# A change to a kernel

A Trainium2 kernel in raw Bass. Each change is traced through the code before it is run; then its result is given, and at the end why.

## The inputs

From the reference program:

~~~python
D_MODEL = 1024
BATCH = 1
SEQ = 512
DEPTH = 1
CTX_LEN = 256
GRID_W = 64
HEAD_DIM = 128
N_Q_HEADS = D_MODEL // HEAD_DIM
N_KV_HEADS = N_Q_HEADS // 4
GQA_GROUP = N_Q_HEADS // N_KV_HEADS
ROPE_AXIS_DIM = HEAD_DIM // 2
ROPE_THETA = 10000.0
Q_BLOCK = 128
CONV_DIM = D_MODEL
CONV_WIDTH = 31
PEER_HEADS = 8
PEER_N_KEYS = 128
PEER_EXPERTS = PEER_N_KEYS * PEER_N_KEYS
PEER_TOPK = 16
PEER_KEY_DIM = 256
PEER_HALF = PEER_KEY_DIM // 2
PEER_CHUNK = 128
N_MOD = 6
EPS = 1e-6
Q_W = N_Q_HEADS * HEAD_DIM
KV_W = N_KV_HEADS * HEAD_DIM
IN_SPLITS = (Q_W, Q_W + KV_W, Q_W + 2 * KV_W, Q_W + 2 * KV_W + 2 * CONV_DIM, Q_W + 2 * KV_W + 2 * CONV_DIM + D_MODEL)
IN_W = IN_SPLITS[-1] + D_MODEL
DEPTH_2 = 2
CHUNK = 64
CONV_CH = 512
CONV_WIDTH_2 = 3
GLA_HEADS = 4
GLA_DK = 64
GLA_DV = 128
GLA_KW = GLA_HEADS * GLA_DK
GLA_VW = GLA_HEADS * GLA_DV
GATE_RANK = 16
GATE_NORMALIZER = 16.0
GATE_LOG_MIN = -1.0
MIX_WIDTH = CONV_CH + GLA_VW
D_FF = 2816
N_EXPERTS = 8
TOP_K = 2
def setup_inputs(seed=0):
    out = dict(first_inputs(seed))
    for name, value in second_inputs(seed + 1).items():
        if name != "x":
            out[name + "_2"] = value
    return out
def setup_inputs(seed=0):
    import zlib
    import numpy as np
    out = dict(_drawn_inputs(seed))
    spreads = {}
    factors = {'ctx': 3.351,
     'b_mod': 2.731,
     'q_norm_g': 8.0,
     'k_norm_g': 8.0,
     'conv_b': 7.305,
     'conv_ln_b': 8.0,
     'gk_b_2': 8.0,
     'gla_norm_w_2': 8.0}
    for name, (base, spread) in spreads.items():
        noise = np.random.default_rng([zlib.crc32(name.encode()), seed]).standard_normal(out[name].shape)
        drawn = base * np.exp(spread * noise) if base else spread * noise
        out[name] = __import__('jax').numpy.asarray(drawn.astype(out[name].dtype))
    for name, factor in factors.items():
        out[name] = (out[name] * factor).astype(out[name].dtype)
    return out
~~~

## The kernel

This version passes the check below. Parts that the changes do not touch are left out, as marked.

~~~python
from contextlib import ExitStack, contextmanager
import numpy as np
import concourse.bass as bass
from concourse import mybir
F32 = mybir.dt.float32
U32 = mybir.dt.uint32
I32 = mybir.dt.int32
F32R = mybir.dt.float32r
ACT = mybir.ActivationFunctionType
ALU = mybir.AluOpType
AX = mybir.AxisListType
ds = bass.ds
P = 128
D = 1024
KT = D // P
T = 512
TT = T // P
# ... lines 18 to 28 left out
GH, GDK, GDV, GCH = 4, 64, 128, 64
NCH = T // GCH
CONV2 = 4
TAPS2 = 3
FF = 2816
FT = FF // P
NE = 8
EPS, LN_EPS = 1e-6, 1e-5
ALPHA = 4.0 ** 0.25
SLOTS = 4
# ... lines 39 to 47 left out
ROWS = 20
# ... lines 49 to 61 left out
VECTORS = {}
def _vector_columns():
    at = 0
# ... lines 65 to 70 left out
        VECTORS[name] = (at, width)
# ... lines 72 to 76 left out
    at = 0
# ... lines 78 to 85 left out
        self.sem, self.base = sem, 0
    def at(self, n):
        return self.base + n
    def close(self, n):
        self.base += n
# ... lines 91 to 97 left out
class Program:
# ... lines 99 to 103 left out
        self.used = 0
    def sb(self, name, shape, dt=F32, scope=None):
        return (scope or self.ctx).enter_context(self.nc.sbuf_tensor(name, shape, dt))
    def ps(self, name, shape, dt=F32):
        return self.ctx.enter_context(self.nc.psum_tensor(name, shape, dt))
    def sig(self, name):
        if name not in self.signals:
            self.signals[name] = Signal(self.ctx.enter_context(self.nc.semaphore(name)))
        return self.signals[name]
    def vec(self, name, i=0, n=1):
        at, _ = VECTORS[name]
        return self.vectors[:, ds(at + i, n)]
    def const(self, name, rows=P, a=0, b=None):
        at, w = CONSTS[name]
        return self.consts[0:rows, at + a:at + (w if b is None else b)]
# ... lines 119 to 148 left out
    def slabs(self, pe, first, n, product, every=1):
# ... lines 150 to 184 left out
    def round_slab(self, act, s, base, i):
        rounded = self.sig("slab_rounded")
        act.wait_ge(self.landed[(base + i) % SLOTS], 16 * ((base + i) // SLOTS + 1))
        if i >= 2:
            act.wait_ge(self.slab_used, base + i - 1)
        act.activation(s.high[:, i % 2, :], self.ring[(base + i) % SLOTS][:, 0:D], ACT.Copy).then_inc(rounded.sem, 1)
    def split_slabs(self, pool, s, base, n):
        rounded, split = self.sig("slab_rounded"), self.sig("slab_split")
        for i in range(n):
            pool.wait_ge(rounded.sem, rounded.at(i + 1))
            pool.tensor_tensor(s.low[:, i % 2, :], self.ring[(base + i) % SLOTS][:, 0:D], s.high[:, i % 2, :].bitcast(F32),
                               ALU.subtract).then_inc(split.sem, 1)
    def round_source(self, act, s, src):
        rounded = self.sig("h_rounded")
        for k in range(KT):
            act.activation(s.hhigh[:, k, :], src[:, k, :], ACT.Copy).then_inc(rounded.sem, 1)
    def split_source(self, dve, s, src):
        rounded, split = self.sig("h_rounded"), self.sig("h_split")
        for k in range(KT):
            dve.wait_ge(rounded.sem, rounded.at(k + 1))
            dve.tensor_tensor(s.hlow[:, k, :], src[:, k, :], s.hhigh[:, k, :].bitcast(F32), ALU.subtract).then_inc(split.sem, 1)
    def fine(self, pe, s, offset=0, source=None, ready=0):
        split, h_split = self.sig("slab_split"), self.sig("h_split")
        hhigh, hlow = (s.hhigh, s.hlow) if source is None else source
# ... lines 209 to 219 left out
    def close_split(self, slabs, sources=1):
# ... lines 221 to 228 left out
    def normalise(self, src, width, eps, outs, centre=False, also=None, averages=True):
        nc, squares = self.nc, self.squares
        squared, summed, rooted, inverted = (self.sig(n) for n in ("squared", "summed", "rooted", "inverted"))
        centred, averaged, scaled, normed = (self.sig(n) for n in ("centred", "averaged", "scaled", "normed"))
        total = self.side[:, 0, 0:width]
        mean = self.side[:, 1, 0:width]
        root, inv = self.stat[:, 0, 0:width], self.stat[:, 1, 0:width]
        ones = self.const("ones")
# ... lines 237 to 274 left out
            def _(pe):
                if centre and averages:
                    for k in range(KT):
                        mm = pe.matmul(mean, ones, src[:, k, 0:width], start=k == 0, stop=k == KT - 1)
                    mm.then_inc(averaged.sem, 1)
                if also is not None:
                    also[1](pe)
                for k in range(KT):
                    pe.wait_ge(squared.sem, squared.at(k + 1))
                    mm = pe.matmul(total, ones, squares[:, k, 0:width], start=k == 0, stop=k == KT - 1)
                mm.then_inc(summed.sem, 1)
# ... lines 286 to 294 left out
    def norm_act(self, act, s, eps, scale, bias):
        squared, summed, rooted, centred = (self.sig(n) for n in ("squared", "summed", "rooted", "centred"))
        scaled, normed, rounded = (self.sig(n) for n in ("scaled", "normed", "h_rounded"))
# ... lines 298 to 300 left out
        act.wait_ge(summed.sem, summed.at(1))
        act.activation(self.stat[:, 0, :], self.side[:, 0, :], ACT.Sqrt, bias=self.eps[eps], scale=1.0 / D).then_inc(rooted.sem, 1)
        for k in range(KT):
            act.wait_ge(scaled.sem, scaled.at(k + 1))
            act.activation(self.h[:, k, :], self.x[:, k, :], ACT.Identity, scale=scale(k), bias=bias(k)).then_inc(normed.sem, 1)
            act.activation(s.hhigh[:, k, :], self.x[:, k, :], ACT.Identity, scale=scale(k), bias=bias(k)).then_inc(rounded.sem, 1)
    def norm_dve(self, dve, s, gain, bias, scale, shift):
        centred, rooted, inverted, scaled = (self.sig(n) for n in ("centred", "rooted", "inverted", "scaled"))
        normed, rounded, split, folded = (self.sig(n) for n in ("normed", "h_rounded", "h_split", "folded"))
        dve.tensor_tensor(s.fold[:, 0, :], gain, scale, ALU.mult).then_inc(folded.sem, 1)
        dve.tensor_tensor(s.fold[:, 1, :], bias, scale, ALU.mult).then_inc(folded.sem, 1)
# ... lines 312 to 315 left out
        dve.wait_ge(rooted.sem, rooted.at(1))
        dve.reciprocal(self.stat[:, 1, :], self.stat[:, 0, :]).then_inc(inverted.sem, 1)
        dve.wait_ge(inverted.sem, inverted.at(1))
        dve.wait_ge(folded.sem, folded.at(3))
        for k in range(KT + 1):
            if k < KT:
                dve.tensor_tensor(self.x[:, k, :], self.x[:, k, :], self.stat[:, 1, :], ALU.mult).then_inc(scaled.sem, 1)
            if k:
                dve.wait_ge(normed.sem, normed.at(k))
                dve.wait_ge(rounded.sem, rounded.at(k))
                dve.tensor_tensor(s.hlow[:, k - 1, :], self.h[:, k - 1, :], s.hhigh[:, k - 1, :].bitcast(F32), ALU.subtract).then_inc(split.sem, 1)
    def spin(self, pe, n):
        for _ in range(n):
            pe.matmul(self.side[:, 3, 0:2 * P], self.const("ones"), self.consts[:, 0:2 * P], start=True, stop=True)
    def norm_pe(self, pe):
        squared, summed = self.sig("squared"), self.sig("summed")
        self.spin(pe, 4)
        for k in range(KT):
            pe.wait_ge(squared.sem, squared.at(k + 1))
# ... lines 335 to 352 stand in the diff
            pe.wait_ge(self.taken, self.used + j - SLOTS + 1)
            product(j, j).then_inc(self.slab_used, 1)
    def close_norm(self):
        for name, n in (("centred", KT), ("squared", KT), ("summed", 1), ("rooted", 1), ("inverted", 1), ("scaled", KT), ("normed", KT), ("folded", 3)):
            self.sig(name).close(n)
    def fetch_row(self, eng, s, rows, columns, n):
        j = n % ROW_SLOTS
        landed, dotted = self.sig(f"row_slab_landed{j}"), self.sig("row_dotted")
        if n >= ROW_SLOTS:
            eng.wait_ge(dotted.sem, dotted.at(n - ROW_SLOTS + 1))
# ... lines 363 to 366 left out
        at = s.mring[n % ROW_SLOTS]
        dve.tensor_tensor_reduce(at, at, cond, 1.0, 0.0, ALU.mult, ALU.add, out).then_inc(dotted.sem, 1)
    def add_bias(self, dve, out, bias, n):
        dotted, biased = self.sig("row_dotted"), self.sig("mod_biased")
        dve.wait_ge(dotted.sem, dotted.at(n))
        dve.tensor_tensor(out, out, bias, ALU.add).then_inc(biased.sem, 1)
# ... lines 373 to 378 left out
    def second_gains(self, dve, layer):
        at = layer * NMOD
        self.add_bias(dve, self.mod2[:, at:at + NMOD], self.vec("ada_b", at, NMOD), NMOD)
        for n, part in enumerate((1, 2, 4, 5)):
            dve.tensor_scalar(self.cooked[:, 3 + 4 * layer + n, :], self.mod2[:, at + part * KT:at + (part + 1) * KT],
                              1.0, None, ALU.add).then_inc(self.sig("cooked").sem, 1)
    def gain_of(self, dve, row, at, name):
        cooked = self.sig("cooked")
        dve.scalar_tensor_tensor(self.cooked[:, row, :], at, 1.0, self.vec(name, 0, KT), ALU.add, ALU.mult).then_inc(cooked.sem, 1)
    def begin(self, s):
        nc, d, sig = self.nc, self.d, self.sig
        ready, loaded, arrived = sig("cond_ready"), sig("loaded"), sig("x_loaded")
        squared, summed, rooted, inverted = sig("squared"), sig("summed"), sig("rooted"), sig("inverted")
        scaled, normed, cooked, biased = sig("scaled"), sig("normed"), sig("cooked"), sig("mod_biased")
# ... lines 393 to 399 left out
        with nc.Block() as block:
            @block.sync
            def _(sp):
                self.issue(sp, MODS + SLOTS)
            @block.scalar
            def _(act):
                act.dma_start(self.vectors[:], d["vectors"]).then_inc(sig("vectors_loaded").sem, 16)
# ... lines 407 to 422 left out
                for n, (src, squares, width) in enumerate(sources):
                    for k in range(KT):
                        act.wait_ge(scaled.sem, scaled.at(KT * n + k + 1))
                        act.activation(outs[n][:, k, 0:width], squares[:, k, 0:width], ACT.Identity, scale=self.cooked[:, n, k:k + 1],
                                       bias=self.mod[:, k, n:n + 1]).then_inc(normed.sem, 1)
                act.wait_ge(sig("small_loaded").sem, sig("small_loaded").at(16))
            @block.tensor
            def _(pe):
# ... lines 431 to 436 left out
                def square_sum(n):
                    src, squares, width = sources[n]
# ... lines 439 to 450 left out
            def _(dve):
                def inverse(n):
                    src, squares, width = sources[n]
                    dve.wait_ge(rooted.sem, rooted.at(n + 1))
                    dve.reciprocal(inverses[n], roots[n]).then_inc(inverted.sem, 1)
                def products(n):
                    src, squares, width = sources[n]
# ... lines 458 to 483 left out
        side_ready, side_taken = self.sig("side_ready"), self.sig("side_taken")
        base, KV = self.used, 4
        fine, N = base + KV, 40
        added, averaged = self.sig("x_summed"), self.sig("averaged")
        with nc.Block() as block:
            @block.sync
            def _(sp):
                self.issue(sp, base + KV + N + SLOTS)
# ... lines 492 to 506 left out
                pe.matmul(self.side[:, 2, :], self.const("ones"), s.sum[:], start=True, stop=True).then_inc(averaged.sem, 1)
# ... lines 508 to 590 left out
        base = self.used
# ... lines 592 to 594 left out
        centred, squared, rooted, inverted, scaled, normed = (self.sig(n) for n in ("centred", "squared", "rooted", "inverted", "scaled", "normed"))
        root, inv, mean = self.stat[:, 0, :], self.stat[:, 1, :], self.side[:, 2, :]
        with self.nc.Block() as block:
            @block.sync
            def _(sp):
                for row, who in enumerate((0, 2)):
                    sp.dma_start(self.crow[:, row, :], self.d["cond"][:, who, :]).then_inc(second.sem, 16)
                self.issue(sp, base + KT + SLOTS)
# ... lines 603 to 621 left out
                act.wait_ge(self.sig("summed").sem, self.sig("summed").at(1))
# ... lines 623 to 649 left out
        for signal in (centred, squared, scaled, normed):
# ... lines 651 to 658 left out
    def attend(self, s):
        sig = self.sig
        squared, summed, rooted, inverted = sig("h_squared"), sig("h_summed"), sig("h_rooted"), sig("h_inverted")
        tabled, turned, products, rotated = sig("q_staged"), sig("h_turned"), sig("h_products"), sig("h_rotated")
        lined, spread, normed, ranked = sig("diagonal"), sig("side_ready"), sig("h_normed"), sig("cond_ready")
        scored, topped, biased = sig("scored"), sig("topped"), sig("biased")
        powered, inverse, probable = sig("powered"), sig("inverse"), sig("probable")
        flipped, moved_a, moved_b = sig("flipped"), sig("moved_a"), sig("moved_b")
        weighted, kept = sig("weighted"), sig("kept")
        scale = float(P) ** -0.5
        TILES = HEADS * TT
        KEYS = KV_HEADS * TT + KV_HEADS * CTX // P
        flat = lambda tile: tile.rearrange("p a n -> p (a n)")
        sums = self.side[:, 0, 0:KEYS + TILES]
# ... lines 673 to 685 left out
            def _(sp):
                sp.dma_start(self.x[:], self.d["x"]).then_inc(sig("x_again").sem, 16)
                sp.wait_ge(sig("x_again").sem, sig("x_again").at(16))
# ... lines 689 to 710 left out
                        mm = pe.transpose(flips(st // 4)[:, st % 4, :], s.p[:, n % 2, st * P:(st + 1) * P], self.const("ident"))
# ... lines 712 to 757 left out
                    act.activation(s.diag[:, c, :], self.const("ident"), ACT.Copy, scale=s.inv[:, c:c + 1]).then_inc(lined.sem, 1)
# ... lines 759 to 853 left out
        for signal in (scored, topped, biased, powered, inverse, probable, flipped, moved_a, moved_b):
# ... lines 855 to 870 left out
        base = self.used
        merged, squared, summed = self.sig("merged"), self.sig("squared"), self.sig("summed")
# ... lines 873 to 876 left out
            def _(sp):
                self.issue(sp, base + 2 * KT + SLOTS)
# ... lines 879 to 930 left out
    def flip_tiles(self, src, dst, to_natural, after=None, ahead=False):
        flipped, copied = self.sig("tiles_flipped"), self.sig("tiles_copied")
# ... lines 933 to 939 left out
                def _(sp):
                    self.issue(sp, self.used + SLOTS)
# ... lines 942 to 951 left out
                        mm = pe.transpose(at, tile, self.const("ident"))
# ... lines 953 to 970 left out
        chain, soft = self.sig("pick_chain"), self.sig("soft_chain")
# ... lines 972 to 1036 left out
        sig, d = self.sig, self.d
        row_used, coefficient = sig("row_used"), sig("coefficient")
        pe_used, lined, gelued = sig("pe_row_used"), sig("diagonal"), sig("gelued")
        soft, powered, weighted = sig("soft_chain"), sig("w_powered"), sig("h_inverted")
        keyed, scored, staged = sig("keys_loaded"), sig("key_scored"), sig("key_staged")
        rooted, inverted, scaled, normed = sig("rooted"), sig("inverted"), sig("scaled"), sig("normed")
        flipped, y_copied, y_flipped, y_added = sig("tiles_flipped"), sig("row_added"), sig("x_flipped"), sig("merged")
        y_squared, y_summed, y_rooted, y_scaled = sig("h_squared"), sig("h_summed"), sig("h_rooted"), sig("h_normed")
        summed, chain, post = sig("summed"), sig("pick_chain"), sig("residual_chain")
        landed = [sig(f"row_landed{j}") for j in range(ROWS)]
        base, n = self.used, 2 * PH
# ... lines 1048 to 1051 left out
        sums, y_turned, total = flat(self.side[:, 0:2, :]), self.side[:, 2:4, :], self.side[:, 2, 0:P]
# ... lines 1053 to 1068 left out
            def _(sp):
                sp.dma_start(s.keys, d["keys"]).then_inc(keyed.sem, 16)
                self.issue(sp, base + n + SLOTS)
# ... lines 1072 to 1172 left out
                def line(g, j):
                    number = PTOP * g + j
                    if number >= DIAGS:
                        act.wait_ge(pe_used.sem, pe_used.at(number - DIAGS + 1))
                    act.activation(s.diag[:, number % DIAGS, :], self.const("ident"), ACT.Copy, scale=s.coef[:, g % 2, j:j + 1]).then_inc(lined.sem, 1)
# ... lines 1178 to 1302 left out
        for j, signal in enumerate(landed):
            signal.close(16 * len([row for row in consumer if row % ROWS == j]))
        for signal in (row_used, pe_used, lined):
            signal.close(PTOP * HEADS_ALL)
        for signal in (coefficient, gelued, soft, powered, weighted):
# ... lines 1308 to 1317 left out
        for signal in (flipped, y_copied, y_flipped, y_squared, y_summed, y_rooted, y_scaled):
# ... lines 1319 to 1322 left out
    def mix_in(self, s, layer, gain=None, bias=None, gains=None, biases=None, scale=None, shift=None):
        base = self.used
        sig = self.sig
        chain, low, gate, split = sig("mix_chain"), sig("low"), sig("decay"), sig("slab_split")
        N, QK, V = 24, 16, 20
        with self.nc.Block() as block:
            @block.sync
            def _(sp):
                self.issue(sp, base + N + SLOTS)
# ... lines 1332 to 1361 left out
            def _(pool):
                self.split_slabs(pool, s, base, N)
# ... lines 1364 to 1408 left out
            def _(dve):
# ... lines 1410 to 1431 left out
                dve.wait_ge(gate.sem, gate.at(2))
                dve.scalar_tensor_tensor(s.b[:], s.z[:], -1.0, s.z[:], ALU.mult, ALU.max).then_inc(gate.sem, 1)
                dve.wait_ge(gate.sem, gate.at(5))
# ... lines 1435 to 1439 left out
                dve.tensor_tensor(s.z[:].rearrange("p a (n c) -> p (a n) c", c=GCH),
                                          chunks[:, :, GCH - 1:GCH].to_broadcast([P, 2 * NCH, GCH]), chunks, ALU.subtract).then_inc(gate.sem, 1)
                dve.wait_ge(self.taken, base + 16)
                dve.wait_ge(gate.sem, gate.at(9))
                step(dve.scalar_tensor_tensor(s.qk[:, 0:2, :], s.qk[:, 0:2, :], float(GDK) ** -0.5, s.eb[:], ALU.mult, ALU.mult))
                step(dve.tensor_tensor(s.enb[:], s.enb[:], s.qk[:, 2:4, :], ALU.mult))
                step(dve.tensor_tensor(s.kout[:], s.z[:], s.qk[:, 2:4, :], ALU.mult))
                s.steps = n[0]
        chain.close(s.steps)
        low.close(3)
        gate.close(9)
        self.close_split(N)
# ... lines 1452 to 1469 stand in the diff
                    mm.then_inc(flipped.sem, 1)
                for h in range(GH):
                    pe.wait_ge(masked.sem, masked.at(h + 1))
                    for t in range(TT):
                        at = slice(t * P, (t + 1) * P)
# ... lines 1475 to 1512 stand in the diff
                    dve.wait_ge(flipped.sem, flipped.at(p + 1))
                    for r in range(2):
                        dve.tensor_scalar(s.kon[:, r, p, :], self.side[:, p, :], half[:, r:r + 1], None, ALU.mult).then_inc(parted.sem, 1)
# ... lines 1516 to 1601 stand in the diff
    def dense_up(self, s, gain, bias, gains, biases, scale, shift):
        base = self.used
        made, halved, done = self.sig("hidden_made"), self.sig("hidden_rounded"), self.sig("hidden_split")
        N = 2 * FT
        with self.nc.Block() as block:
            @block.sync
            def _(sp):
                self.issue(sp, base + N + SLOTS)
            @block.tensor
            def _(pe):
                self.norm_pe(pe)
                self.fine_pair(pe, s)
                self.fine_rest(pe, s)
                self.slabs(pe, SLOTS, N - SLOTS, self.fine(pe, s, SLOTS, ready=None))
            @block.gpsimd
            def _(pool):
                self.split_slabs(pool, s, base, N)
            @block.scalar
            def _(act):
                def high(f):
                    act.wait_ge(made.sem, made.at(f + 1))
                    act.activation(s.hidden[0][:, f, :], s.ab[2 * (f % 2)], ACT.Copy).then_inc(halved.sem, 1)
# ... lines 1624 to 1626 left out
                for i in range(N):
                    f, part = divmod(i, 2)
                    act.wait_ge(self.slab_used, base + i + 1)
# ... lines 1630 to 1633 left out
                    act.activation(s.ab[2 * (f % 2) + part], self.bank[:, i % SLOTS, :], ACT.Copy if part else ACT.Silu).then_inc(self.taken, 1)
# ... lines 1635 to 1640 left out
            def _(dve):
                def low(f):
                    dve.wait_ge(halved.sem, halved.at(f + 1))
                    dve.tensor_tensor(s.hidden[1][f], s.ab[2 * (f % 2)], s.hidden[0][:, f, :].bitcast(F32), ALU.subtract).then_inc(done.sem, 1)
                self.norm_dve(dve, s, gains, biases, scale, shift)
                for f in range(FT):
                    dve.wait_ge(self.taken, base + 2 * f + 2)
                    dve.tensor_tensor(s.ab[2 * (f % 2)], s.ab[2 * (f % 2)], s.ab[2 * (f % 2) + 1], ALU.mult).then_inc(made.sem, 1)
                    low(f)
        for signal in (made, halved, done):
# ... lines 1651 to 1654 left out
    def dense_down(self, s, gain):
        base, N, WIDTH = self.used, 2 * KT, HALF_FT * P
        columns = list(range(NMOD, 2 * NMOD))
        each = NMOD // KT
        chain, rounded, split = self.sig("residual_chain"), self.sig("slab_rounded"), self.sig("slab_split")
        second, ready = self.sig("second_cond"), self.sig("cond_ready")
        x_summed, averaged = self.sig("x_summed"), self.sig("averaged")
        with self.nc.Block() as block:
            @block.sync
            def _(sp):
                sp.dma_start(self.crow[:, 1, :], self.d["cond"][:, 2, :]).then_inc(second.sem, 16)
                self.issue(sp, base + N + SLOTS)
# ... lines 1667 to 1680 left out
                pe.matmul(self.side[:, 1, :], self.const("ones"), s.sum[:], start=True, stop=True).then_inc(averaged.sem, 1)
            @block.gpsimd
            def _(pool):
                for i in range(N):
                    pool.wait_ge(rounded.sem, rounded.at(i + 1))
                    pool.tensor_tensor(s.low[:, i % 2, :], self.ring[(base + i) % SLOTS][:, 0:WIDTH], s.high[:, i % 2, :].bitcast(F32),
                                       ALU.subtract).then_inc(split.sem, 1)
            @block.scalar
            def _(act):
                def round_slab(i):
                    act.wait_ge(self.landed[(base + i) % SLOTS], 16 * ((base + i) // SLOTS + 1))
                    if i >= 2:
                        act.wait_ge(self.slab_used, base + i - 1)
                    act.activation(s.high[:, i % 2, :], self.ring[(base + i) % SLOTS][:, 0:WIDTH], ACT.Copy).then_inc(rounded.sem, 1)
# ... lines 1695 to 1736 left out
        sig, d = self.sig, self.d
        centred, squared, summed, rooted = sig("centred"), sig("squared"), sig("summed"), sig("rooted")
        inverted, scaled, normed = sig("inverted"), sig("scaled"), sig("normed")
        flipped, copied, stored = sig("tiles_flipped"), sig("tiles_copied"), sig("tokens_stored")
        routed, member, ranked, chain = sig("routed"), sig("member"), sig("ranked"), sig("route_chain")
        weights, numbered, marked, placed = sig("route_exp"), sig("numbered"), sig("places_marked"), sig("slots_placed")
        at = 2 * KT * 16
        FLIPS = TT * KT // 4
        total, mean = self.side[:, 0, :], self.side[:, 1, :]
        root, inv = self.stat[:, 0, :], self.stat[:, 1, :]
# ... lines 1747 to 1749 left out
            def _(sp):
                for t in range(TT):
                    sp.wait_ge(copied.sem, copied.at(TT + t + 1))
                    sp.dma_start(s.tokens[t * P:(t + 1) * P, :], s.hn[:, t, :]).then_inc(stored.sem, 16)
                sp.wait_ge(stored.sem, stored.at(16 * TT))
# ... lines 1755 to 1909 left out
            def _(pool):
                pool.iota(s.token[:], pattern=[[0, TOP2], [P, TT]], base=0, channel_multiplier=1).then_inc(numbered.sem, 1)
# ... lines 1912 to 1930 left out
        sig, d = self.sig, self.d
        used, gathered, numbered = sig("moe_used"), sig("slots_gathered"), sig("slots_numbered")
        flipped, x_rounded, ready = sig("x_flipped"), sig("x_rounded"), sig("x_ready")
# ... lines 1934 to 1962 left out
            def _(sp):
                def slabs(of, column):
                    e = sp.value_load(s.owner[0:1, ds(column, 1)], min_val=0, max_val=NE - 1)
                    for i in range(MOE_SLABS):
                        sp.wait_ge(split.sem, split.at(MOE_SLABS * of["step"] + i + 1))
                        if i == s.kept_over:
                            sp.wait_ge(x_kept.sem, x_kept.at(16 * TT))
                        sp.dma_start(s.wring[i % MOE_SLOTS], weights[ds(e * MOE_SLABS + i, 1)].rearrange("a p n -> (a p) n")
                                     ).then_inc(landed[i % MOE_SLOTS].sem, 16)
                with sp.Fori(0, DOUBLES) as i:
                    slabs(single(i), i + DOUBLES)
                    slabs(double(i), i)
                for j in range(TAILS):
                    slabs(tail(j), 2 * DOUBLES + j)
# ... lines 1977 to 2074 left out
                def round_slab(step, i):
                    act.wait_ge(landed[i % MOE_SLOTS].sem, landed[i % MOE_SLOTS].at(16 * (PER * step + i // MOE_SLOTS + 1)))
                    act.wait_ge(used.sem, used.at(MOE_SLABS * step + i + 1))
                    act.activation(s.high[:, i % ROUNDED, :], s.wring[i % MOE_SLOTS], ACT.Copy).then_inc(rounded.sem, 1)
# ... lines 2079 to 2207 left out
            def _(sp):
                sp.dma_start(s.xn, s.kept_x.rearrange("(t p) n -> p t n", p=P)).then_inc(back.sem, 16)
                sp.dma_start(s.last, self.d["last"]).then_inc(loaded.sem, 16)
                for t in range(TT):
                    sp.wait_ge(scaled.sem, scaled.at(t + 1))
                    sp.dma_start(self.d["out"][t * P:(t + 1) * P, :], s.y[:, t, :]).then_inc(done.sem, 16)
                sp.wait_ge(done.sem, done.at(16 * TT))
            @block.gpsimd
            def _(pool):
                for t in range(TT):
                    for c in range(TOP2):
                        j = c * TT + t
                        pool.indirect_dma_start(out=s.rows[:, j, :], out_offset=None, in_=s.slots_y,
                                                in_offset=bass.IndirectOffsetOnAxis(ap=s.slot[:, j:j + 1], axis=0)).then_inc(rows[j].sem, 16)
            @block.tensor
            def _(pe):
                for k in range(KT):
                    pe.wait_ge(lined.sem, lined.at(k + 1))
                    mm = pe.matmul(gain[:, k * P:(k + 1) * P], self.const("ones"), s.diag[:, k, :], start=True, stop=True)
                mm.then_inc(spread.sem, 1)
# ... lines 2228 to 2284 left out
    def build(self):
        nc, d = self.nc, self.d
        with self.ctx:
# ... lines 2288 to 2313 left out
                def _(dve):
                    dve.memset(eps[:, 0:1], EPS)
                    dve.memset(eps[:, 1:2], LN_EPS)
                    dve.memset(eps[:, 2:3], 1.0)
# ... lines 2318 to 2419 left out
            for layer in range(2):
                with ExitStack() as scope:
# ... lines 2422 to 2431 left out
                    with ExitStack() as inner:
# ... lines 2433 to 2437 left out
                        s.hhigh = self.over(f"mix_hhigh{layer}", self.squares, [P, KT, T])
                        s.hlow = self.sb(f"mix_hlow{layer}", [P, KT, T], F32R, scope=inner)
                        s.high = self.sb(f"mix_high{layer}", [P, 2, D], F32R, scope=inner)
                        s.low = self.sb(f"mix_low{layer}", [P, 2, D], F32R, scope=inner)
                        if layer:
                            s.fold = self.sb("mix_fold", [P, 2, KT], scope=inner)
                            self.mix_in(s, layer, vec("ln2_g"), vec("ln2_b"), self.vec("ln2_g", 0, KT), self.vec("ln2_b", 0, KT),
                                        self.cooked[:, 7, :], self.mod2[:, NMOD:NMOD + KT])
                        else:
                            self.mix_in(s, layer)
                    with ExitStack() as inner:
# ... lines 2449 to 2466 stand in the diff
                        class s:
                            pass
                        s.hidden = (self.sb("hidden_high", [P, FT, T], F32R, scope=scope),)
                        hidden_low = self.sb("hidden_low", [P, FT, T], F32R, scope=scope)
                        s.hidden += ([hidden_low[:, f, :] for f in range(FT)],)
                        with ExitStack() as inner:
                            own = self.sb("ffn_ab", [P, 2, T], scope=inner)
                            s.ab = [self.stat[:, 0, :], self.stat[:, 1, :], own[:, 0, :], own[:, 1, :]]
                            s.high = self.sb("ffn_high", [P, 2, D], F32R, scope=inner)
                            s.low = self.sb("ffn_low", [P, 2, D], F32R, scope=inner)
                            s.hhigh = self.over("ffn_hhigh", self.squares, [P, KT, T])
# ... lines 2478 to 2568 left out
            def _(sp):
                sp.dma_start(out, ap).then_inc(sem, 16)
                sp.wait_ge(sem, 16)
# ... lines 2572 to 2577 left out
def _mixer(w):
    slabs = _slabs(w[:, 0:24 * P], W_IN2_ORDER)
# ... lines 2580 to 2673 left out
~~~

## The check

Each version is built for the chip and then run in the instruction-level simulator with its race detector on. The run must end, and the outputs must be finite and agree with the reference within bounds. A version can fail by a data race, a semaphore race, a deadlock, NaN or inf, wrong values, a read of memory that it has not written, or a refusal by the build. The simulator fills memory that was never written with NaN and refuses most reads of bytes that still belong to an earlier tile.

## Change 1, to the kernel above

~~~diff
--- before.py
+++ after.py
@@ -335,18 +335,21 @@
             mm = pe.matmul(self.side[:, 0, :], self.const("ones"), self.squares[:, k, :], start=k == 0, stop=k == KT - 1)
         mm.then_inc(summed.sem, 1)
         self.spin(pe, 16)
+    def fine_chunk(self, pe, s, k):
+        h_split = self.sig("h_split")
+        pe.wait_ge(h_split.sem, h_split.at(k + 1))
+        at = slice(k * P, (k + 1) * P)
+        for slot in range(2):
+            for n, (w, x) in enumerate(((s.high, s.hhigh), (s.low, s.hhigh), (s.high, s.hlow))):
+                mm = pe.matmul(self.bank[:, slot, :], w[:, slot, at], x[:, k, :], start=k == 0 and n == 0, stop=k == KT - 1 and n == 2)
+            if k == KT - 1:
+                mm.then_inc(self.slab_used, 1)
     def fine_pair(self, pe, s):
-        split, h_split = self.sig("slab_split"), self.sig("h_split")
+        split = self.sig("slab_split")
         pe.wait_ge(self.taken, self.used - SLOTS + 2)
         pe.wait_ge(split.sem, split.at(2))
         for k in range(KT):
-            pe.wait_ge(h_split.sem, h_split.at(k + 1))
-            at = slice(k * P, (k + 1) * P)
-            for slot in range(2):
-                for n, (w, x) in enumerate(((s.high, s.hhigh), (s.low, s.hhigh), (s.high, s.hlow))):
-                    mm = pe.matmul(self.bank[:, slot, :], w[:, slot, at], x[:, k, :], start=k == 0 and n == 0, stop=k == KT - 1 and n == 2)
-                if k == KT - 1:
-                    mm.then_inc(self.slab_used, 1)
+            self.fine_chunk(pe, s, k)
     def fine_rest(self, pe, s):
         product = self.fine(pe, s, ready=None)
         for j in range(2, SLOTS):
@@ -1452,18 +1455,32 @@
         if layer:
             self.close_norm()
         self.used += N
-    def linear_attention(self, s, layer):
+    def attend_linearly(self, s, layer, gain):
+        base = self.used
         sig = self.sig
-        masked, scored, weighed = sig("k_masked"), sig("gla_scored"), sig("gla_weighed")
-        flipped, parted, added, chain = sig("kout_flipped"), sig("kout_parted"), sig("kv_made"), sig("state_chain")
+        flipped, masked, scored, weighed, parted = sig("k_flipped"), sig("masked"), sig("scored"), sig("weighed"), sig("parted")
+        added, chain = sig("state_added"), sig("state_chain")
         made, squared, summed, rooted = sig("o_made"), sig("o_squared"), sig("o_summed"), sig("o_rooted")
-        oc = sig("o_chain")
+        oc, lined, spread = sig("o_chain"), sig("diagonal"), sig("side_ready")
+        rounded, split, slab_split = sig("h_rounded"), sig("h_split"), sig("slab_split")
+        moved, x_summed, averaged = sig("residual_chain"), sig("x_summed"), sig("averaged")
         half = self.const("half")
         qin = s.qk[:, 0:2, :]
         PAIRS = GH // 2
+        EACH = NCH // 2 + NCH - 2
+        sums = self.bank[:, 2, 0:GH * TT]
+        inverse = lambda h: self.bank[:, 3 - h % 2, :]
         with self.nc.Block() as block:
+            @block.sync
+            def _(sp):
+                self.issue(sp, base + KT + SLOTS)
             @block.tensor
             def _(pe):
+                def spread_inverse(h):
+                    pe.wait_ge(lined.sem, lined.at(h + 1))
+                    if h >= 2:
+                        pe.wait_ge(oc.sem, oc.at(GH + h))
+                    pe.matmul(inverse(h), self.const("ones"), s.diag[:, h, :], start=True, stop=True).then_inc(spread.sem, 1)
                 for p in range(PAIRS):
                     for t in range(TT):
                         mm = pe.transpose(self.side[:, p, t * P:(t + 1) * P], s.kout[:, p, t * P:(t + 1) * P], self.const("ident"))
@@ -1475,38 +1492,86 @@
                         mm = pe.matmul(self.bank[:, h, at], s.kmask[:, h, at], qin[:, h // 2, at], start=True, stop=True)
                     mm.then_inc(scored.sem, 1)
                 for p in range(PAIRS):
-                    after = weighed if p == 0 else parted
-                    pe.wait_ge(after.sem, after.at(GH))
                     if p == 0:
-                        pe.wait_ge(parted.sem, parted.at(2))
+                        pe.wait_ge(parted.sem, parted.at(GH))
+                    else:
+                        pe.wait_ge(weighed.sem, weighed.at(GH))
                     for n in range(NCH):
-                        place = (self.bank if p == 0 else self.side)[:, n // 2, (n % 2) * 2 * P:(n % 2 + 1) * 2 * P]
+                        place = (self.side if p == 0 else self.bank)[:, n // 2, (n % 2) * 2 * P:(n % 2 + 1) * 2 * P]
                         mm = pe.matmul(place, s.kon[:, n % 2, p, (n // 2) * P:(n // 2 + 1) * P],
                                        s.v[:, n // 2, 2 * p:2 * p + 2, :].rearrange("p a n -> p (a n)"), start=True, stop=True)
                         if n % 2:
                             mm.then_inc(added.sem, 1)
                 for h in range(GH):
                     p = h // 2
-                    pe.wait_ge(chain.sem, chain.at((p + 1) * (NCH // 2 + NCH - 2)))
-                    if p == 0 and h == 0:
-                        pass
+                    pe.wait_ge(chain.sem, chain.at((p + 1) * EACH))
                     for t in range(TT):
-                        pe.matmul(self.bank[:, h, t * P:(t + 1) * P], s.v[:, t, h, :], s.a[:, h, t * P:(t + 1) * P],
+                        pe.matmul(self.side[:, h, t * P:(t + 1) * P], s.v[:, t, h, :], s.a[:, h, t * P:(t + 1) * P],
                                   start=True, stop=False, skip_group_check=True)
                         for r in range(2):
                             n = 2 * t + r
                             if n:
-                                mm = pe.matmul(self.bank[:, h, n * GCH:(n + 1) * GCH],
+                                mm = pe.matmul(self.side[:, h, n * GCH:(n + 1) * GCH],
                                                s.state[:, p, n - 1, (h % 2) * P:(h % 2 + 1) * P],
                                                qin[:, p, n * GCH:(n + 1) * GCH], start=False, stop=r == 1, skip_group_check=True)
                     mm.then_inc(made.sem, 1)
                 for h in range(GH):
                     pe.wait_ge(squared.sem, squared.at(h + 1))
-                    if h == 0:
-                        pe.wait_ge(chain.sem, chain.at(PAIRS * (NCH // 2 + NCH - 2)))
-                    pe.matmul(self.side[:, h, :], self.const("ones"), s.sq[:, h, :], start=True, stop=True).then_inc(summed.sem, 1)
+                    for t in range(TT):
+                        mm = pe.matmul(sums[:, h * TT + t:h * TT + t + 1], s.sq[:, h, t * P:(t + 1) * P], self.const("ones", b=1), start=True, stop=True)
+                mm.then_inc(summed.sem, 1)
+                pe.wait_ge(slab_split.sem, slab_split.at(2))
+                for k in range(CONV2):
+                    self.fine_chunk(pe, s, k)
+                spread_inverse(0)
+                spread_inverse(1)
+                for h in range(GH):
+                    self.fine_chunk(pe, s, CONV2 + h)
+                    if h + 2 < GH:
+                        spread_inverse(h + 2)
+                self.fine_rest(pe, s)
+                self.slabs(pe, SLOTS, KT - SLOTS, self.fine(pe, s, SLOTS, ready=None))
+                self.spin(pe, 4)
+                pe.wait_ge(x_summed.sem, x_summed.at(KT - 1))
+                pe.matmul(self.side[:, 1, :], self.const("ones"), s.sum[:], start=True, stop=True).then_inc(averaged.sem, 1)
+            @block.gpsimd
+            def _(pool):
+                self.split_slabs(pool, s, base, KT)
+            @block.scalar
+            def _(act):
+                def line(h):
+                    for t in range(TT):
+                        n = h * TT + t
+                        mm = act.activation(s.diag[:, h, t * P:(t + 1) * P], self.const("ident"), ACT.Copy, scale=s.inv[:, n:n + 1])
+                    mm.then_inc(lined.sem, 1)
+                def round_chunk(k):
+                    act.activation(s.hhigh[:, k, :], s.y[:, k, :], ACT.Copy).then_inc(rounded.sem, 1)
+                def round_head(h):
+                    act.wait_ge(oc.sem, oc.at(GH + 2 + h))
+                    round_chunk(CONV2 + h)
+                for i in range(2):
+                    self.round_slab(act, s, base, i)
+                for k in range(CONV2):
+                    round_chunk(k)
+                for h in range(GH):
+                    act.wait_ge(made.sem, made.at(h + 1))
+                    act.activation(s.sq[:, h, :], self.side[:, h, :], ACT.Square).then_inc(squared.sem, 1)
+                act.wait_ge(summed.sem, summed.at(1))
+                act.activation(s.root[:], sums, ACT.Sqrt, bias=self.eps[EPS], scale=1.0 / GDV).then_inc(rooted.sem, 1)
+                act.wait_ge(oc.sem, oc.at(GH + 1))
+                line(0)
+                line(1)
+                for h in range(GH):
+                    round_head(h)
+                    if h + 2 < GH:
+                        line(h + 2)
+                for i in range(2, KT):
+                    self.round_slab(act, s, base, i)
             @block.vector
             def _(dve):
+                def low(k):
+                    dve.wait_ge(rounded.sem, rounded.at(k + 1))
+                    dve.tensor_tensor(s.hlow[:, k, :], s.y[:, k, :], s.hhigh[:, k, :].bitcast(F32), ALU.subtract).then_inc(split.sem, 1)
                 for h in range(GH):
                     dve.tensor_scalar(s.kmask[:, h, :], s.enb[:, h // 2, :], half[:, h % 2:h % 2 + 1], None, ALU.mult).then_inc(masked.sem, 1)
                 for p in range(PAIRS):
@@ -1516,86 +1581,59 @@
                 for h in range(GH):
                     dve.wait_ge(scored.sem, scored.at(h + 1))
                     dve.tensor_tensor(s.a[:, h, :].rearrange("p (t n) -> p t n", n=P),
-                                                 self.bank[:, h, :].rearrange("p (t n) -> p t n", n=P),
-                                                 self.const("causal").unsqueeze(1).to_broadcast([P, TT, P]), ALU.mult).then_inc(weighed.sem, 1)
+                                      self.bank[:, h, :].rearrange("p (t n) -> p t n", n=P),
+                                      self.const("causal").unsqueeze(1).to_broadcast([P, TT, P]), ALU.mult).then_inc(weighed.sem, 1)
                 k = 0
                 for p in range(PAIRS):
-                    source = self.bank if p == 0 else self.side
+                    source = self.side if p == 0 else self.bank
                     for n in range(NCH // 2):
                         dve.wait_ge(added.sem, added.at(p * (NCH // 2) + n + 1))
                         dve.tensor_tensor(s.state[:, p, 2 * n:2 * n + 2, :], source[:, n, :].rearrange("p (a m) -> p a m", a=2),
-                                                   self.const("pair").unsqueeze(1).to_broadcast([P, 2, 2 * P]), ALU.mult).then_inc(chain.sem, 1)
+                                          self.const("pair").unsqueeze(1).to_broadcast([P, 2, 2 * P]), ALU.mult).then_inc(chain.sem, 1)
                         k += 1
                     for n in range(1, NCH - 1):
                         dve.wait_ge(chain.sem, chain.at(k))
                         dve.scalar_tensor_tensor(s.state[:, p, n, :], s.state[:, p, n - 1, :],
-                                                          s.eb[:, p, (n + 1) * GCH - 1:(n + 1) * GCH], s.state[:, p, n, :],
-                                                          ALU.mult, ALU.add).then_inc(chain.sem, 1)
+                                                 s.eb[:, p, (n + 1) * GCH - 1:(n + 1) * GCH], s.state[:, p, n, :],
+                                                 ALU.mult, ALU.add).then_inc(chain.sem, 1)
                         k += 1
-                assert k == PAIRS * (NCH // 2 + NCH - 2)
+                assert k == PAIRS * EACH
+                for n in range(CONV2):
+                    low(n)
                 for h in range(GH):
-                    dve.wait_ge(rooted.sem, rooted.at(h + 1))
-                    dve.reciprocal(s.inv[:], s.root[:, h, :]).then_inc(oc.sem, 1)
-                    dve.wait_ge(oc.sem, oc.at(3 * h + 1))
-                    dve.tensor_tensor(s.inv[:], self.bank[:, h, :], s.inv[:], ALU.mult).then_inc(oc.sem, 1)
-                    dve.wait_ge(oc.sem, oc.at(3 * h + 2))
-                    dve.scalar_tensor_tensor(s.y[:, CONV2 + h, :], s.inv[:],
-                                                   self.vectors[:, VECTORS["gla_g"][0] + layer:VECTORS["gla_g"][0] + layer + 1],
-                                                   s.gate[:, h, :], ALU.mult, ALU.mult).then_inc(oc.sem, 1)
-                    dve.wait_ge(oc.sem, oc.at(3 * h + 3))
-            @block.scalar
-            def _(act):
-                for h in range(GH):
-                    act.wait_ge(made.sem, made.at(h + 1))
-                    act.activation(s.sq[:, h, :], self.bank[:, h, :], ACT.Square).then_inc(squared.sem, 1)
-                for h in range(GH):
-                    act.wait_ge(summed.sem, summed.at(h + 1))
-                    act.activation(s.root[:, h, :], self.side[:, h, :], ACT.Sqrt, bias=self.eps[EPS], scale=1.0 / GDV).then_inc(rooted.sem, 1)
-        for signal in (masked, scored, weighed, parted, made, squared, summed, rooted):
-            signal.close(GH)
-        flipped.close(2)
-        added.close(NCH)
-        chain.close(PAIRS * (NCH // 2 + NCH - 2))
-        oc.close(3 * GH)
-    def residual(self, s, src, gain):
-        base = self.used
-        chain, x_summed, averaged = self.sig("residual_chain"), self.sig("x_summed"), self.sig("averaged")
-        with self.nc.Block() as block:
-            @block.sync
-            def _(sp):
-                self.issue(sp, base + KT + SLOTS)
-            @block.tensor
-            def _(pe):
-                self.slabs(pe, 0, SLOTS, self.fine(pe, s))
-                self.slabs(pe, SLOTS, KT - SLOTS, self.fine(pe, s, SLOTS, ready=None))
-                self.spin(pe, 4)
-                pe.wait_ge(x_summed.sem, x_summed.at(KT - 1))
-                pe.matmul(self.side[:, 1, :], self.const("ones"), s.sum[:], start=True, stop=True).then_inc(averaged.sem, 1)
-            @block.gpsimd
-            def _(pool):
-                self.split_slabs(pool, s, base, KT)
-            @block.scalar
-            def _(act):
-                for i in range(2):
-                    self.round_slab(act, s, base, i)
-                self.round_source(act, s, src)
-                for i in range(2, KT):
-                    self.round_slab(act, s, base, i)
-            @block.vector
-            def _(dve):
-                self.split_source(dve, s, src)
+                    dve.wait_ge(made.sem, made.at(h + 1))
+                    dve.scalar_tensor_tensor(s.y[:, CONV2 + h, :], self.side[:, h, :],
+                                             self.vectors[:, VECTORS["gla_g"][0] + layer:VECTORS["gla_g"][0] + layer + 1],
+                                             s.gate[:, h, :], ALU.mult, ALU.mult).then_inc(oc.sem, 1)
+                dve.wait_ge(rooted.sem, rooted.at(1))
+                dve.reciprocal(s.inv[:], s.root[:]).then_inc(oc.sem, 1)
+                for h in range(GH + 1):
+                    if h < GH:
+                        dve.wait_ge(spread.sem, spread.at(h + 1))
+                        dve.wait_ge(oc.sem, oc.at(h + 1))
+                        dve.tensor_tensor(s.y[:, CONV2 + h, :], inverse(h), s.y[:, CONV2 + h, :], ALU.mult).then_inc(oc.sem, 1)
+                    if h:
+                        low(CONV2 + h - 1)
                 for i in range(KT):
                     dve.wait_ge(self.slab_used, base + i + 1)
                     dve.tensor_scalar(self.stat[:, i % 2, :], self.bank[:, i % SLOTS, :], gain(i), None, ALU.mult).then_inc(self.taken, 1)
                     dve.wait_ge(self.taken, base + i + 1)
-                    dve.scalar_tensor_tensor(self.x[:, i, :], self.x[:, i, :], ALPHA, self.stat[:, i % 2, :], ALU.mult, ALU.add).then_inc(chain.sem, 1)
-                    dve.wait_ge(chain.sem, chain.at(i + 1))
+                    dve.scalar_tensor_tensor(self.x[:, i, :], self.x[:, i, :], ALPHA, self.stat[:, i % 2, :], ALU.mult, ALU.add).then_inc(moved.sem, 1)
+                    dve.wait_ge(moved.sem, moved.at(i + 1))
                     if i:
                         if i > 1:
                             dve.wait_ge(x_summed.sem, x_summed.at(i - 1))
                         dve.tensor_tensor(s.sum[:], s.sum[:] if i > 1 else self.x[:, 0, :], self.x[:, i, :], ALU.add).then_inc(x_summed.sem, 1)
+        for signal in (masked, scored, weighed, parted, made, squared, lined, spread):
+            signal.close(GH)
+        summed.close(1)
+        rooted.close(1)
+        flipped.close(2)
+        added.close(NCH)
+        chain.close(PAIRS * EACH)
+        oc.close(2 * GH + 1)
         self.close_split(KT)
-        chain.close(KT)
+        moved.close(KT)
         x_summed.close(KT - 1)
         averaged.close(1)
         self.used += KT
@@ -2449,18 +2487,17 @@
                         s.kmask = s.cch[:, 0:4, :]
                         s.sq = s.cch[:, 4:8, :]
                         s.a = self.sb(f"a{layer}", [P, GH, T], scope=inner)
-                        s.kon = self.squares[:, 0:4, :].rearrange("p (r a) n -> p r a n", r=2)
+                        s.diag = s.a
+                        s.kon = self.squares[:, 4:8, :].rearrange("p (r a) n -> p r a n", r=2)
                         s.state = self.sb(f"state{layer}", [P, 2, NCH, 2 * GDV], scope=inner)
-                        s.root = s.kmask
-                        s.inv = self.stat[:, 0, :]
-                        self.linear_attention(s, layer)
-                    with ExitStack() as inner:
+                        s.root = self.sb(f"gla_root{layer}", [P, GH * TT], scope=inner)
+                        s.inv = self.sb(f"gla_inv{layer}", [P, GH * TT], scope=inner)
                         s.hhigh = self.over(f"res_hhigh{layer}", self.squares, [P, KT, T])
                         s.hlow = self.over(f"res_hlow{layer}", self.h, [P, KT, T])
                         s.high = self.sb(f"res_high{layer}", [P, 2, D], F32R, scope=inner)
                         s.low = self.sb(f"res_low{layer}", [P, 2, D], F32R, scope=inner)
                         s.sum = self.sb(f"res_sum{layer}", [P, T], scope=inner)
-                        self.residual(s, s.y, lambda i: self.cooked[:, 4 + 4 * layer, ds(i, 1)])
+                        self.attend_linearly(s, layer, lambda i: self.cooked[:, 4 + 4 * layer, ds(i, 1)])
                 gain = lambda i: self.cooked[:, 6 + 4 * layer, ds(i, 1)]
                 if layer == 0:
                     with ExitStack() as scope:
~~~

### Trace

1. The diff in order.
 - `fine_chunk` is cut out of `fine_pair`: banks 0 and 1, `h_split`, `slab_used`.
 - `linear_attention` and `residual` become one block, `attend_linearly`, with renamed signals, `lined`, `spread`, a `sync` issue, `sums` in bank 2 and `inverse(h)` in bank 3 or 2.
 - PE: state products use `side` for p=0 and `bank` for p=1. Outputs go to `side`, sums are [P,1] columns, then come spreads mixed with chunks.
 - Pool, ACT and DVE: slab and source rounding join the attention work, and `s.y` is made in two multiplications.
 - Closes: `summed` 1, `rooted` 1, `oc` 2*GH+1.
 - Allocation: `kon` moves to squares 4:8, `diag` is `a`, `root` and `inv` are [P,16], and the residual buffers join the same scope.

2. Helper. `fine_pair` keeps its `taken` wait and the same loop. The new caller omits that wait. Its slots 0 and 1 were drained in the preceding block, and now hold state products for p=1. `chain.at(20)`, awaited at h=2, follows every DVE read of them. Writing banks 0 and 1 is ordered.

3. State products. EACH = 8//2 + 8-2 = 10. Transposes fill side 0 and 1; DVE makes four `kon` parts and increments `parted`. PE waits `parted.at(4)`, then n=0,1 fill the halves of side 0, and n=7 ends in side 3. For p=1, `weighed.at(4)` means that all four bank reads by DVE are complete. Can DVE read side n while PE writes it? `mm.then_inc(added.sem, 1)` comes only on odd n, after both halves. The trips n=1, 3 and 7 match added values 1, 2 and 4. This closes.

4. Outputs. h=0 waits `chain.at(10)`, after all p=0 reads of `side`; h=2 and 3 wait for 20. Does a second `start=True` in the same bank spoil an earlier token tile? The bits are cleared over the bank, but the data stays, and the earlier tile's additions are already issued before it. Within t, the start matmul sets its own 128 columns and the state matmuls add there. For t=0, r=0 nothing is added, so the last `mm` is still r=1. The values stand.

5. Side readers. ACT does `act.activation(s.sq[:, h, :], self.side[:, h, :], ACT.Square)` after `made.at(h+1)`, and DVE reads `self.side[:, h, :]` after the same value. Neither waits for the other. Both are reads, so bytes cannot change between them. The Trainium skill's page on PSUM, though, says that ScalarE and VectorE reading one bank and quadrant at once raise a collision on the chip. Do the printed orders separate them? DVE first completes the state chain and `low(0..3)`, which delays it; that is a likelihood, not an order. This stays open as a possible hazard, dependent on whether the detector counts two reads.

6. Sums. `s.sq[:, h, t*P:(t+1)*P]` is stationary [128,128], and `const("ones", b=1)` is [128,1]; the result is one token total per partition in column 4h+t. The last column is 15, inside `sums` of width 16. Each matmul starts and stops alone, so bit clearing harms nothing. The bank 2 reader was finished by chain 20. `summed` is raised on the last matmul, which completes last, and `at(1)` and `close(1)` agree.

7. Root and spread. ACT writes `root`; `rooted.at(1)` lets DVE write `inv`. `oc` then stands at 4 output products plus 1, and ACT waits `GH + 1` = 5. `diag` covers `a`; PE's last read of `a` came before `made` 4, which leads through `squared` and `summed` to ACT. `line(0)` writes four diagonal blocks with `inv` columns 0..3. Ones times that gives the token's inverse on every partition, in the token order of `s.y`. Correct layout.

8. Bank reuse by `inverse`: h=0 bank 3, h=1 bank 2, h=2 bank 3, h=3 bank 2. Is `sums` overwritten before ACT reads it? The spread for h=1 waits `lined` 2, behind `rooted`, so no. h=2 waits `oc.at(6)`, the product of head 0; h=3 waits 7, the product of head 1. Final value is 9, equal to `close(2 * GH + 1)`.

9. The handoff to the rest of the residual. The products raise `oc` to 6..9, and `round_head(h)` waits 6+h. `low(4+h)` waits `rounded` 5+h. Does `fine_rest` write bank 2 or 3 under a DVE read? `fine_chunk(7)` waits `h_split` 8, which follows `rounded` 8, which follows `oc` 9, the last product's completion. Ordered.

10. Cycle test. PE issues chunks 0..3, which need `low(0..3)`; ACT has rounded them before its squares. PE then issues spreads 0 and 1, so DVE can do product 0, product 1 and `low(4)`. Chunk 4 passes. ACT, after `round_head(0)`, makes line 2; spread 2 permits product 2, then `low(5)`. Spread 3 permits product 3 and `low(6)`; after that `low(7)` needs only `round_head(3)`. ACT rounds slab 2 after its heads, waiting `base + 1`, supplied by chunk 7. No cycle.

11. Overlays. `hhigh` chunks 0..3 cover squares 0..3, while `kon` is now squares 4..7. Chunk 4 is rounded after `oc` 6, long after PE read `kon`. Squares 4..7 were inside the old mix `hhigh`, whose readers ended with that block. `hlow` covers `self.h`, and `low(0)` may now write it while PE reads `v`, `state` and `qin`. `state` is its own allocation; the allocations of `v`, `gate` and `qk` are left out, so no fault can be claimed there. `s.y[4..7]` is likewise written while PE continues with later heads; its allocation is left out too.

12. Space. `a` is 8 KiB, `state` 16, high and low 16, `sum` 2, and the small pair 128 bytes: about 42 KiB in one scope, where the larger old scope held 24. The mix scope held at least 32. The growth over that is at most about 10 KiB, and the total cannot be formed from the printed lines.

13. Operands. The output product reads one PSUM tensor and an SBUF gate; the inverse product reads one PSUM tensor and `y`. Pool touches only ring, high and low in SBUF. The joined `spin` writes side 3 after DVE's last side read, which preceded `h_split` 8. The average goes to side 1 as before. These are legal.

14. Shared names. `scored`, `diagonal` and `side_ready` are used elsewhere too; all uses here are through `at`, each gets four increments, and `close(GH)` moves the base by four. `moved` closes KT and `x_summed` KT-1, matching eight and seven increments.

15. Weighing. No certain fault appears. The riskiest ordering, DVE's inverse reads against PE's later slab writes, is closed by `h_split.at(k + 1)` at k=7 after `oc` 9. The remaining risks are the two unordered reads of one side bank in step 5, the unprinted placements behind the early `hlow` writes, and the space total. A pass is the likelier result, with a bank conflict as the leading alternative.

Verdict before the run: it passes the check (chance of passing: 70 in 100).

### Result

The version failed with a data race.

~~~text
PsumBankConflict: PSUM bank conflict (core 0): DVE READ(psum) and the earlier Activation READ(psum) both use PSUM bank 4, partitions 0-31, and nothing orders them: the earlier instruction is Activation instruction #1114 and engine DVE is only synchronized with Activation instructions through #1113.
Prior Instruction I-15307 : ACT Activation wait:S[o_made]>=1 out=[dt.float32@h_set+2048:[[4096, 128], [1, 512]]] in=[dt.float32@psum_set+2048:[[4096, 128], [1, 512]], 0, 1, 0] func=ActivationFunctionType.Square  update:S[o_squared]++1
Current Instruction I-15428 : DVE TensorScalarPtr wait:S[o_made]>=1 out=[dt.float32@y0_set+2048:[[4096, 128], [1, 512]]] in=[dt.float32@psum_set+2048:[[4096, 128], [1, 512]], dt.float32@vectors_sb_set+519:[[561, 128], [1, 1]], dt.float32@ggate0_set:[[2048, 128], [1, 512]]] op0=AluOpType.mult reverse0=False op1=AluOpType.mult reverse1=False apply_transpose=False is_tensor_scalar_addr=False is_scalar_tensor_tensor=True is_tensor_tensor_scan=False negate_second_output=False  update:S[o_chain]++1
~~~

## Trying a fix

Step 5 found this fault. PSUM bank 4 is `side` 0: Activation's Square and DVE's gated product both wait only `o_made` >= 1. DVE must instead wait for `squared`, which Activation instruction #1114 raises, at every h.

~~~diff
--- before.py
+++ after.py
@@ -1602,5 +1602,5 @@
                     low(n)
                 for h in range(GH):
-                    dve.wait_ge(made.sem, made.at(h + 1))
+                    dve.wait_ge(squared.sem, squared.at(h + 1))
                     dve.scalar_tensor_tensor(s.y[:, CONV2 + h, :], self.side[:, h, :],
                                              self.vectors[:, VECTORS["gla_g"][0] + layer:VECTORS["gla_g"][0] + layer + 1],
~~~

`squared` at h+1 follows the Square of head h, which itself waited `made` at h+1, so DVE stays behind both PE and Activation. The four squares need no later DVE product, so no cycle forms, and no count or allocation changes. The message places `sq` in `h_set`, under `hlow`; `low(4 + h)` comes after PE's sums through the spreads. A fault in left-out lines is the remaining risk. Chance of passing: 88 in 100.

The patched version passed the check.

The pass bears out step 5: waiting on `squared` orders the two reads. The patched version was not run on a chip. This cures the fault: for each head the Square now reads the bank first, and DVE reads it after. "DVE must instead wait for `squared`" is too strong: ACT could wait for `oc.at(h + 1)` before each Square. That `sq` lies under `hlow` rests partly on left-out lines.

## Why change 1 failed

The rule comes from the message and from the Trainium skill's PSUM page: two engines on one bank and quadrant must be ordered, two reads included. In the old `linear_attention`, DVE read a head's outputs in PSUM only after `rooted.at(h + 1)`, which follows that head's Square through `squared` and `summed`. On a chip the results are at risk whenever the reads overlap; the page measures an error and mostly wrong data for colliding readers.

The trace in hindsight. Step 5 found the exact pair and then left it "dependent on whether the detector counts two reads". The PSUM page it cited already counts reads against reads as a collision. The check asks for an order, so DVE's delay by the state chain and `low(0..3)` counts for nothing.



The removed line `dve.wait_ge(rooted.sem, rooted.at(h + 1))` beside the new `dve.wait_ge(made.sem, made.at(h + 1))` showed the lost order before the run.

Step 15 then judged a pass likelier although no printed line orders the pair, and its "No certain fault appears" was wrong. The recounted values in steps 3, 4, 7, 8, 9 and 12 hold: `chain` 10 and 20, `oc` 5 to 9, and about 42 KiB for the scope.

To carry over. When a change alters the waits before an access to PSUM, check that something orders it against every access by another engine to the same bank and quadrant, reads against reads included. Two engines that wait for the same PE increment are not ordered against each other by that wait alone.
